# A change to a kernel

A Trainium2 kernel in Tile for eight cores. Each change is traced through the code before it is run; then its result is given, and at the end why.

## The inputs

From the reference program:

~~~python
D_MODEL = 1024
BATCH = 1
SEQ = 1024
DEPTH = 1
HEAD_DIM = 64
MIX_WIDTH = D_MODEL
ATTN_WIDTH = MIX_WIDTH // 2
FOURIER_WIDTH = MIX_WIDTH - ATTN_WIDTH
N_FOURIER_GROUPS = FOURIER_WIDTH // HEAD_DIM
N_Q_HEADS = ATTN_WIDTH // HEAD_DIM
Q_PER_KV = 4
N_KV_HEADS = N_Q_HEADS // Q_PER_KV
KV_WIDTH = N_KV_HEADS * HEAD_DIM
IN_PROJ_WIDTH = FOURIER_WIDTH + ATTN_WIDTH + 2 * KV_WIDTH
WINDOW = 128
BLOCK = 128
N_BUCKETS = 32
MAX_DISTANCE = 128
N_EXPERTS = 16
CAPACITY_FACTOR = 2
D_EXPERT = 1024
N_ADA = 6
EPS = 1e-6
kernel_name = "hybrid_fourier_window_gqa_ec_moe_block"
_drawn_inputs = setup_float32
def setup_float32(seed: int = 0) -> dict:
    key = jax.random.key(0)
    ks = jax.random.split(key, 18)
    f32 = jnp.float32
    nrm = lambda k, shape, s: jax.random.normal(k, shape, f32) * s
    L, D = DEPTH, D_MODEL
    return {
        "x": nrm(ks[0], (BATCH, SEQ, D), 1.0),
        "c": nrm(ks[1], (BATCH, D), 1.0),
        "rel_bias": nrm(ks[2], (N_BUCKETS, N_Q_HEADS), 0.5),
        "w_ada": nrm(ks[3], (L, D, N_ADA * D), 0.5 * D ** -0.5),
        "b_ada": nrm(ks[4], (L, N_ADA * D), 0.02),
        "norm_mix_g": 1.0 + nrm(ks[5], (L, D), 0.02),
        "norm_ffn_g": 1.0 + nrm(ks[6], (L, D), 0.02),
        "w_in": nrm(ks[7], (L, D, IN_PROJ_WIDTH), D ** -0.5),
        "w_fourier": nrm(ks[8], (L, N_FOURIER_GROUPS, HEAD_DIM, HEAD_DIM), HEAD_DIM ** -0.5),
        "b_fourier": nrm(ks[9], (L, N_FOURIER_GROUPS, HEAD_DIM), 0.02),
        "q_norm_g": 1.0 + nrm(ks[10], (L, HEAD_DIM), 0.02),
        "k_norm_g": 1.0 + nrm(ks[11], (L, HEAD_DIM), 0.02),
        "sink": nrm(ks[12], (L, N_Q_HEADS), 1.0),
        "w_out": nrm(ks[13], (L, MIX_WIDTH, D), MIX_WIDTH ** -0.5),
        "w_router": nrm(ks[14], (L, D, N_EXPERTS), D ** -0.5),
        "w_gate": nrm(ks[15], (L, N_EXPERTS, D, D_EXPERT), D ** -0.5),
        "w_up": nrm(ks[16], (L, N_EXPERTS, D, D_EXPERT), D ** -0.5),
        "w_down": nrm(ks[17], (L, N_EXPERTS, D_EXPERT, D), D_EXPERT ** -0.5),
    }
def setup_float32(seed=0):
    import zlib
    import numpy as np
    out = dict(_drawn_inputs(seed))
    spreads = {}
    factors = {'rel_bias': 4.848,
     'b_ada': 3.583,
     'norm_mix_g': 8.0,
     'norm_ffn_g': 8.0,
     'b_fourier': 8.0,
     'q_norm_g': 8.0,
     'k_norm_g': 8.0,
     'sink': 8.0}
    for name, (base, spread) in spreads.items():
        noise = np.random.default_rng([zlib.crc32(name.encode()), seed]).standard_normal(out[name].shape)
        drawn = base * np.exp(spread * noise) if base else spread * noise
        out[name] = __import__('jax').numpy.asarray(drawn.astype(out[name].dtype))
    for name, factor in factors.items():
        out[name] = (out[name] * factor).astype(out[name].dtype)
    return out
def setup_inputs():
    return {k: jnp.asarray(v).astype(jnp.bfloat16) for k, v in setup_float32(0).items()}
~~~

## The kernel

This version passes the check below. Parts that the changes do not touch are left out, as marked.

~~~python
import numpy as np
from concourse import bass, mybir
A = mybir.AluOpType
AF = mybir.ActivationFunctionType
AX = mybir.AxisListType
BF = mybir.dt.bfloat16
F16 = mybir.dt.float16
F32 = mybir.dt.float32
ALL8 = ("core_a", "core_b", "hbm")
NEG = -1e30
EPS = 1e-6
SYNC = mybir.DependencyInfo(mybir.DependencyClass.Sync, mybir.DependencyReason.DATA)
I32 = mybir.dt.int32
GROUP = [list(range(8))]
# ... lines 15 to 22 left out
def _constants():
# ... lines 24 to 26 left out
    cs = np.zeros((8, 128, 8, 256), np.float16)
# ... lines 28 to 33 left out
    dc = np.zeros((128, 256), np.float16)
    for h in range(2):
        s = slice(64 * h, 64 * h + 64)
        dc[s, s] = np.cos(a6) / 8
# ... lines 38 to 47 left out
    edge = np.zeros((8, 2), np.float32)
    edge[0, 0] = NEG
    edge[7, 1] = NEG
    return cs.reshape(8, 128, 2048), dc, onehot, edge
def kernel(tc, ins, outs):
# ... lines 53 to 55 left out
    cs_d = nc.inline_tensor(cs_np, name="dft_cs")
    dc_d = nc.inline_tensor(dc_np, name="dft_ch")
    oh_d = nc.inline_tensor(oh_np, name="bucket_onehot")
    edge_d = nc.inline_tensor(edge_np, name="edge_mask")
    scr = nc.dram_tensor("bias_rows", [8, 512], BF)
    V, S, G, T, Y = nc.vector, nc.scalar, nc.gpsimd, nc.tensor, nc.sync
    def after(later, earlier):
        tc.add_manual_dep(later.ins, earlier.ins.name, SYNC, reason="keep the DMA engines free for an exchange")
        return later
    order = tc.manual_schedule(engines={mybir.EngineType.PE, mybir.EngineType.SP})
    with tc.sbuf_pool(name="keep", bufs=1) as keep, tc.psum_pool(name="ps", bufs=4) as pp, \
            tc.psum_pool(name="pt", bufs=2) as ptt, tc.psum_pool(name="ph", bufs=2) as phh, order:
        def bank(dt=F32):
            return pp.tile([128, 512 if dt == F32 else 1024], dt, name="ps")
        def tbank(dt=F32):
            return ptt.tile([128, 512 if dt == F32 else 1024], dt, name="pt")
        def hbank(dt=F32):
            return phh.tile([128, 512 if dt == F32 else 1024], dt, name="ph")
        wg = [keep.tile([128, 8, 1024], BF, name=f"wg{e}") for e in range(2)]
        wu = [keep.tile([128, 8, 1024], BF, name="wu0"), None]
        xn_all = [keep.tile([128, 8, 256], F16, name=f"xn_all{c}") for c in range(4)]
        x1 = keep.tile([128, 1024], F32, name="x1")
        g2b = keep.tile([128, 1024], F32, name="g2b")
        aff_r = keep.tile([128, 8, 3], F32, name="aff_r")
# ... lines 80 to 90 stand in the diff
        ones16 = keep.tile([128, 8], F16, name="ones16")
        half16 = keep.tile([128, 1], F16, name="half16")
        code = keep.tile([128, 8, 2], I32, name="code")
        mod = mod_all[:].rearrange("p r j -> p (r j)")
        def diag_like(t, pattern_step, base, op, cm):
            V.memset(t[:], 1.0)
            G.affine_select(out=t[:], in_=t[:], compare_op=op, fill=0.0, base=base,
                            pattern=[[pattern_step, 128]], channel_multiplier=cm)
        one_cm = tc.sbuf_pool(name="one", bufs=1)
        rot_cm = tc.sbuf_pool(name="rot", bufs=3)
        with tc.collective(replica_groups=GROUP, shared_outs=[mod_all[:], u_all[:], aff_r[:]] + [t[:] for t in xn_all], sems=7) as cc, \
                one_cm as one, rot_cm as rot:
            c8 = one.tile([128, 8], BF, name="c8")
# ... lines 104 to 110 stand in the diff
            bada = one.tile([1, 768], BF, name="bada")
            S.dma_start(out=bada[:], in_=ins["b_ada"][:, :])
            rb = one.tile([33, 8], BF, name="rb")
            V.memset(rb[32:33], NEG)
            S.dma_start(out=rb[0:32], in_=ins["rel_bias"][:, :])
            oh = one.tile([33, 512], F16, name="oh")
            S.dma_start(out=oh[:], in_=oh_d[:, :])
# ... lines 118 to 123 stand in the diff
            S.dma_start(out=small[8:16], in_=ins["norm_ffn_g"][0].rearrange("(k p) -> k p", p=128))
            S.dma_start(out=small[16:20], in_=ins["b_fourier"][0].rearrange("(k g) d -> k (g d)", g=2))
            for row, name in ((20, "q_norm_g"), (21, "k_norm_g")):
                S.dma_start(out=small[row:row + 1].rearrange("o (h c) -> o h c", h=2), in_=ins[name][:, :].unsqueeze(1).to_broadcast([1, 2, 64]))
            brow = one.tile([8, 512], BF, name="brow")
            diag_like(id16, -1, 0, A.is_equal, 1)
# ... lines 130 to 142 stand in the diff
                S.activation(out=dst, in_=dst, func=AF.Exp, scale=-0.5)
            ce = one.tile([128, 8], F32, name="ce")
            V.tensor_scalar(out=ce[:], in0=c8[:], scalar1=-1.0, scalar2=80.0, op0=A.mult, op1=A.min)
            S.activation(out=ce[:], in_=ce[:], func=AF.Exp)
            V.tensor_scalar_add(ce[:], ce[:], 1.0)
# ... lines 148 to 195 stand in the diff
            xnT = one.tile([128, 8, 384], F16, name="xnT")
# ... lines 197 to 203 stand in the diff
                    tps = bank()
                    for i in range(4):
                        d = half * 4 + i
                        T.matmul(tps[:, i * 128:(i + 1) * 128], lhsT=xt[:, t, d * 128:(d + 1) * 128], rhs=dg[:, t], start=True, stop=True)
                    dst = xnT[:, half * 4:half * 4 + 4, t * 128:(t + 1) * 128]
                    if half == 0:
# ... lines 210 to 215 stand in the diff
                if d % 2:
                    S.activation(out=hT[:, d], in_=xnT[:, d], func=AF.Identity, scale=G1[:, d:d + 1], bias=mod[:, d:d + 1])
# ... lines 218 to 224 stand in the diff
            kss = one.tile([128, 14], F32, name="kss")
            kn = one.tile([128, 3, 128], F16, name="kn")
            kbank = [bank(), bank()]
            qps, ups = bank(), bank()
            for d in range(8):
# ... lines 230 to 275 stand in the diff
            yps = hbank()
            prs, lpss = {}, {}
# ... lines 278 to 288 stand in the diff
                prs[h] = rot.tile([128, 384], F16, name="pr", bufs=5)
                S.activation(out=prs[h][:], in_=lps[:, 0:384], func=AF.Exp, bias=nm[:, h:h + 1], accum_out=den[:, h:h + 1])
            def weigh(h):
                kv = h // 4
                lo = slice(64 * kv, 64 * kv + 64)
                ptp = tbank(F16)
                for t in range(3):
                    T.transpose(ptp[:, t * 128:(t + 1) * 128], prs[h][:, t * 128:(t + 1) * 128], id16[:])
                pT = rot.tile([128, 384], F16, name="pT", bufs=4)
# ... lines 298 to 304 left out
                    T.matmul(yps[:, h * 64:(h + 1) * 64], lhsT=pT[:, t * 128:(t + 1) * 128], rhs=v_sb[:, t, lo], start=(t == 0), stop=(t == 2))
            dbanks = {}
            def fourier(ct):
                if ct % 2 == 0:
                    dbanks[ct // 2] = hbank()
                dps = dbanks[ct // 2][:, (ct % 2) * 256:(ct % 2) * 256 + 256]
                for r in range(8):
                    T.matmul(dps, lhsT=u_all[:, r, ct * 128:(ct + 1) * 128], rhs=cs[:, r], start=(r == 0), stop=(r == 7))
# ... lines 313 to 321 stand in the diff
                    mix(h - 5, *held[h - 5])
                if h in (6, 7, 8, 9):
                    fourier(h - 6)
                if h == 1:
                    wout = one.tile([128, 8, 1024], BF, name="wout")
# ... lines 327 to 345 stand in the diff
            V.tensor_tensor(out=den[:], in0=den[:], in1=sk[:], op=A.add)
            V.reciprocal(den[:], den[:])
            ya = one.tile([128, 512], F16, name="ya")
            V.tensor_tensor(out=ya[:].rearrange("p (h c) -> p h c", h=8), in0=yps[:].rearrange("p (h c) -> p h c", h=8),
                            in1=den[:].unsqueeze(2).to_broadcast([128, 8, 64]), op=A.mult)
            fps = tbank()
            for ct in range(4):
                yfp = fps[:, ct * 128:(ct + 1) * 128]
                T.matmul(yfp, lhsT=ab[:, ct, 0:128], rhs=cu[:, ct, 0:128], start=True, stop=False)
                T.matmul(yfp, lhsT=ab[:, ct, 128:256], rhs=cu[:, ct, 128:256], start=False, stop=True)
            V.tensor_tensor(out=yT[:, 0:4], in0=fps[:].rearrange("p (a b) -> p a b", a=4), in1=vec[:, 16:20].unsqueeze(2).to_broadcast([128, 4, 128]), op=A.add)
            ytp = tbank(F16)
# ... lines 358 to 368 stand in the diff
            xn2T = one.tile([128, 1024], F16, name="xn2T")
            rps = hbank()
            def send(c):
                inc = cc.remote_dma_broadcast_einops(xn_all[c][:], x1h[:, c * 256:(c + 1) * 256], remote_sem=cc.sems[3 + c], repeat="R p c -> S p R c")
                cc.wait_inc(cc.sems[3 + c], inc, acquire=[xn_all[c][:]])
            def turn(c):
                for d in (2 * c, 2 * c + 1):
                    T.transpose(xtp[:, d * 128:(d + 1) * 128], x1h[:, d * 128:(d + 1) * 128], id16[:])
                if c % 2:
                    sl = slice((c - 1) * 256, (c + 1) * 256)
                    V.tensor_copy(xn2T[:, sl], xtp[:, sl])
            for c in range(4):
                sl = slice(c * 256, c * 256 + 256)
# ... lines 382 to 387 left out
                junk = rot.tile([128, 1024], BF, name="junk")
# ... lines 389 to 402 left out
            rmx = one.tile([128, 1], F32, name="rmx")
            rsum = one.tile([128, 1], F32, name="rsum")
            lg = one.tile([128, 16], F32, name="lg")
            aff = one.tile([128, 16], F32, name="aff")
            pay = one.tile([128, 8, 3], F32, name="pay")
            V.tensor_copy(pay[:, :, 2], ss2[:].to_broadcast([128, 8]))
            V.scalar_tensor_tensor(out=lg[:], in0=rps[:, 0:16], scalar=ss2[:], in1=rbase[:], op0=A.mult, op1=A.add)
            V.tensor_reduce(out=rmx[:], in_=lg[:], op=A.max, axis=AX.X)
# ... lines 411 to 426 stand in the diff
                for half in range(2):
                    aps = bank()
                    for i in range(4):
                        R = half * 4 + i
                        T.transpose(aps[:, i * 128:(i + 1) * 128], key1[:, R, e:e + 1].to_broadcast([128, 128]), id32[:])
                    if half:
                        S.copy(arow[e][:, half * 512:(half + 1) * 512], aps[:])
                    else:
# ... lines 435 to 482 stand in the diff
                    V.tensor_scalar(out=pick[:, J, e], in0=iota[:], scalar1=rank[:, e, J:J + 1], scalar2=aff_r[:, J, 2:3], op0=A.is_equal, op1=A.mult)
            xT = two.tile([128, 8, 256], F16, name="xT")
            gbank = [bank() for _ in range(4)]
            def gather(J, d):
                T.matmul(gbank[d // 2][:, (d % 2) * 256:(d % 2) * 256 + 256], lhsT=xn_all[d // 2][:, J, (d % 2) * 128:(d % 2) * 128 + 128],
                         rhs=pick[:, J].rearrange("p e s -> p (e s)"), start=(J == 0 and d % 2 == 0), stop=(J == 7), skip_group_check=True)
# ... lines 489 to 502 stand in the diff
                for i in range(4):
                    f = half * 4 + i
                    for d in range(8):
                        T.matmul(ps[:, i * 128:(i + 1) * 128], lhsT=w[e][:, d, f * 128:(f + 1) * 128], rhs=xT[:, d, e * 128:(e + 1) * 128], start=(d == 0), stop=(d == 7))
                return ps
            pT = [two.tile([128, 1024], BF, name=f"pickT{e}") for e in range(2)]
            for e in range(2):
                sgs = []
                for half in range(2):
                    gp = project(wg, e, half)
                    sg = rot2.tile([128, 512], F32, name="sg")
                    S.activation(out=sg[:], in_=gp[:], func=AF.Silu)
                    sgs.append(sg)
                for half in range(2):
                    rps2 = tbank()
                    for i in range(4):
# ... lines 519 to 572 stand in the diff
~~~

## The check

Each version is built for the chip and then run in the instruction-level simulator with its race detector on. The run must end, and the outputs must be finite and agree with the reference within bounds. A version can fail by a data race, a semaphore race, a deadlock, NaN or inf, wrong values, a read of memory that it has not written, or a refusal by the build. The simulator fills memory that was never written with NaN and refuses most reads of bytes that still belong to an earlier tile. Tile gives a tile its slot at its first write; tiles of one tag take their slots in the order in which the code first writes them, while other ready work may be reordered; a deadlock over slots is found when the kernel is built.

## Change 1, to the kernel above

~~~diff
--- before.py
+++ after.py
@@ -80,11 +80,11 @@
         mod_all = keep.tile([128, 8, 6], F32, name="mod_all")
         u_all = keep.tile([128, 8, 512], F16, name="u_all")
         G2 = keep.tile([128, 8], F32, name="G2")
+        mod16 = keep.tile([128, 48], F16, name="mod16")
         id16 = keep.tile([128, 128], F16, name="id16")
         idbf = keep.tile([128, 128], BF, name="idbf")
         id32 = keep.tile([128, 128], F32, name="id32")
         flip = keep.tile([128, 128], BF, name="flip")
-        ltm = keep.tile([128, 128], F16, name="ltm")
         iota = keep.tile([128, 128], F16, name="iota")
         pidx = keep.tile([128, 1], F32, name="pidx")
         eps = keep.tile([128, 1], F32, name="eps")
@@ -104,7 +104,7 @@
             S.dma_start(out=c8[:], in_=ins["c"][0].rearrange("(p k) -> p k", p=128))
             wada = one.tile([128, 8, 768], BF, name="wada")
             w_ada = ins["w_ada"][0].rearrange("(p k) e -> p k e", p=128)
-            for q in range(4):
+            for q in range(2):
                 Y.dma_start(out=wada[:, 2 * q:2 * q + 2], in_=w_ada[:, 2 * q:2 * q + 2])
             pid = Y.partition_id()
             S.preload_act_table_set("natural_log_exp_and_others")
@@ -118,6 +118,8 @@
             xt = one.tile([128, 3, 1024], BF, name="xt")
             for t, shift in ((1, 0), (0, 7), (2, 1)):
                 Y.dma_start(out=xt[:, t], in_=ins["x"][0, bass.ds(((pid + shift) % 8) * 128, 128), :])
+            for q in range(2, 4):
+                Y.dma_start(out=wada[:, 2 * q:2 * q + 2], in_=w_ada[:, 2 * q:2 * q + 2])
             small = one.tile([32, 128], BF, name="small")
             V.memset(small[:], 0.0)
             S.dma_start(out=small[0:8], in_=ins["norm_mix_g"][0].rearrange("(k p) -> k p", p=128))
@@ -130,13 +132,11 @@
             diag_like(idbf, -1, 0, A.is_equal, 1)
             diag_like(flip, 1, -127, A.is_equal, 1)
             diag_like(id32, -1, 0, A.is_equal, 1)
-            diag_like(ltm, 1, 0, A.is_gt, -1)
             G.iota(iota[:], pattern=[[1, 128]], base=0, channel_multiplier=0, allow_small_or_imprecise_dtypes=True)
             G.iota(pidx[:], pattern=[[0, 1]], base=0, channel_multiplier=1, allow_small_or_imprecise_dtypes=True)
             V.memset(ones16[:], 1.0)
             V.memset(half16[:], 0.5)
-            for R in range(8):
-                V.memset(code[:, R], 2 * (7 - R))
+            G.iota(code[:], pattern=[[-256, 8], [0, 2]], base=2046, channel_multiplier=-2)
             V.memset(eps[:], EPS)
             def rsqrt(dst, src, scale):
                 S.activation(out=dst, in_=src, func=AF.Ln, scale=scale, bias=eps[:])
@@ -148,48 +148,17 @@
             V.reciprocal(ce[:], ce[:])
             ca = one.tile([128, 8], F16, name="ca")
             V.tensor_tensor(out=ca[:], in0=ce[:], in1=c8[:], op=A.mult)
-            mps = hbank()
-            for k in range(8):
-                for j in range(6):
-                    T.matmul(mps[:, j:j + 1], lhsT=wada[:, k, j * 128:j * 128 + 128], rhs=ca[:, k:k + 1],
-                             start=(k == 0 and j == 0), stop=False, skip_group_check=True)
-            for j in range(6):
-                T.matmul(mps[:, j:j + 1], lhsT=bada[:, j * 128:j * 128 + 128], rhs=ones16[0:1, 0:1], start=False, stop=(j == 5), skip_group_check=True)
-            mod_me = one.tile([128, 6], F32, name="mod_me")
-            gate1 = V.tensor_copy(mod_me[:], mps[:, 0:6])
-            inc = cc.remote_dma_broadcast_einops(mod_all[:], mod_me[:], remote_sem=cc.sems[0], repeat="R p j -> S p R j")
-            cc.wait_inc(cc.sems[0], inc, acquire=[mod_all[:]])
             bps = tbank()
             T.matmul(bps[0:8, :], lhsT=rb[:], rhs=oh[:], start=True, stop=True)
             S.copy(brow[:], bps[0:8, :])
             Y.dma_start(out=scr[:, :], in_=brow[:])
-            win = one.tile([128, 8, 1280], BF, name="win")
-            w_in = ins["w_in"][0].rearrange("(k p) e -> p k e", p=128)
-            for q in range(4):
-                after(Y.dma_start(out=win[:, 2 * q:2 * q + 2], in_=w_in[:, 2 * q:2 * q + 2]), gate1)
-            bias = one.tile([128, 8, 384], BF, name="bias")
-            Y.dma_start(out=bias[:], in_=bass.AP(scr[:, :].tensor, 0, [[1, 128], [512, 8], [1, 384]]))
-            sink = one.tile([128, 8], BF, name="sink")
-            Y.dma_start(out=sink[:], in_=ins["sink"][0].partition_broadcast(128))
-            edge = one.tile([128, 2], F32, name="edge")
-            Y.dma_start(out=edge[:], in_=edge_d[bass.ds(pid, 1), :].to_broadcast([128, 2]))
-            dc = one.tile([128, 256], F16, name="dc")
-            Y.dma_start(out=dc[:], in_=dc_d[:, :])
-            wf = one.tile([128, 4, 128], BF, name="wf")
-            V.memset(wf[:], 0.0)
-            for h in range(2):
-                Y.dma_start(out=wf[64 * h:64 * h + 64, :, 64 * h:64 * h + 64],
-                            in_=ins["w_fourier"][0].rearrange("(k g) c d -> g c k d", g=2)[h])
-            wr = one.tile([128, 8, 16], BF, name="wr")
-            Y.dma_start(out=wr[:], in_=ins["w_router"][0].rearrange("(k p) e -> p k e", p=128))
-            cs = one.tile([128, 8, 256], F16, name="cs")
-            Y.dma_start(out=cs[:].rearrange("p k c -> p (k c)"), in_=cs_d[bass.ds(pid, 1), :, :].rearrange("o p c -> (o p) c"))
-            sps = tbank(BF)
-            T.transpose(sps[:, 0:32], small[:], idbf[0:32, 0:32])
-            vec = one.tile([128, 32], F32, name="vec")
-            V.tensor_copy(vec[:], sps[:, 0:32])
-            qk_g = one.tile([128, 1], F32, name="qk_g")
-            V.scalar_tensor_tensor(out=qk_g[:], in0=vec[:, 20:21], scalar=0.125, in1=vec[:, 21:22], op0=A.mult, op1=A.mult)
+            mps = hbank()
+            def modulate(ks):
+                for k in ks:
+                    for j in range(6):
+                        T.matmul(mps[:, j:j + 1], lhsT=wada[:, k, j * 128:j * 128 + 128], rhs=ca[:, k:k + 1],
+                                 start=(k == 0 and j == 0), stop=False, skip_group_check=True)
+            modulate(range(4))
             xss = one.tile([128, 3], F32, name="xss")
             xrs = one.tile([128, 3], F32, name="xrs")
             dg = one.tile([128, 3, 128], F16, name="dg")
@@ -197,7 +166,10 @@
             hT = one.tile([128, 8, 384], F16, name="hT")
             for t in (1, 0, 2):
                 junk = rot.tile([128, 1024], BF, name="junk")
-                S.activation(out=junk[:], in_=xt[:, t], func=AF.Square, accum_out=xss[:, t:t + 1])
+                if t:
+                    S.activation(out=junk[:], in_=xt[:, t], func=AF.Square, accum_out=xss[:, t:t + 1])
+                else:
+                    V.scalar_tensor_tensor(out=junk[:], in0=xt[:, t], scalar=1.0, in1=xt[:, t], op0=A.mult, op1=A.mult, accum_out=xss[:, t:t + 1])
                 rsqrt(xrs[:, t:t + 1], xss[:, t:t + 1], 1.0 / 1024)
                 V.tensor_scalar(out=dg[:, t], in0=id16[:], scalar1=xrs[:, t:t + 1], scalar2=None, op0=A.mult)
                 for half in range(2):
@@ -210,6 +182,49 @@
                         V.tensor_copy(dst, tps[:].rearrange("p (a b) -> p a b", a=4))
                     else:
                         S.copy(dst, tps[:].rearrange("p (a b) -> p a b", a=4))
+            modulate(range(4, 8))
+            for j in range(6):
+                T.matmul(mps[:, j:j + 1], lhsT=bada[:, j * 128:j * 128 + 128], rhs=ones16[0:1, 0:1], start=False, stop=(j == 5), skip_group_check=True)
+            mod_me = one.tile([128, 6], F32, name="mod_me")
+            gate1 = V.tensor_copy(mod_me[:], mps[:, 0:6])
+            inc = cc.remote_dma_broadcast_einops(mod_all[:], mod_me[:], remote_sem=cc.sems[0], repeat="R p j -> S p R j")
+            cc.wait_inc(cc.sems[0], inc, acquire=[mod_all[:]])
+            win = one.tile([128, 8, 1280], BF, name="win")
+            w_in = ins["w_in"][0].rearrange("(k p) e -> p k e", p=128)
+            dc = one.tile([128, 256], F16, name="dc")
+            Y.dma_start(out=dc[:], in_=dc_d[:, :])
+            wf = one.tile([128, 4, 128], BF, name="wf")
+            V.memset(wf[:], 0.0)
+            for h in range(2):
+                Y.dma_start(out=wf[64 * h:64 * h + 64, :, 64 * h:64 * h + 64],
+                            in_=ins["w_fourier"][0].rearrange("(k g) c d -> g c k d", g=2)[h])
+            Y.dma_start(out=win[:, :, 1024:1280], in_=w_in[:, :, 1024:1280])
+            Y.dma_start(out=win[:, 0:4, 512:1024], in_=w_in[:, 0:4, 512:1024])
+            after(Y.dma_start(out=win[:, 4:8, 512:1024], in_=w_in[:, 4:8, 512:1024]), gate1)
+            Y.dma_start(out=win[:, :, 0:512], in_=w_in[:, :, 0:512])
+            bias = one.tile([128, 8, 384], BF, name="bias")
+            Y.dma_start(out=bias[:], in_=bass.AP(scr[:, :].tensor, 0, [[1, 128], [512, 8], [1, 384]]))
+            sink = one.tile([128, 8], BF, name="sink")
+            Y.dma_start(out=sink[:], in_=ins["sink"][0].partition_broadcast(128))
+            edge = one.tile([128, 2], F32, name="edge")
+            Y.dma_start(out=edge[:], in_=edge_d[bass.ds(pid, 1), :].to_broadcast([128, 2]))
+            wr = one.tile([128, 8, 16], BF, name="wr")
+            Y.dma_start(out=wr[:], in_=ins["w_router"][0].rearrange("(k p) e -> p k e", p=128))
+            cs = one.tile([128, 8, 256], F16, name="cs")
+            Y.dma_start(out=cs[:].rearrange("p k c -> p (k c)"), in_=cs_d[bass.ds(pid, 1), :, :].rearrange("o p c -> (o p) c"))
+            sps = tbank(BF)
+            T.transpose(sps[:, 0:32], small[:], idbf[0:32, 0:32])
+            vec = one.tile([128, 32], F32, name="vec")
+            V.tensor_copy(vec[:], sps[:, 0:32])
+            qk_g = one.tile([128, 1], F32, name="qk_g")
+            V.scalar_tensor_tensor(out=qk_g[:], in0=vec[:, 20:21], scalar=0.125, in1=vec[:, 21:22], op0=A.mult, op1=A.mult)
+            ab = one.tile([128, 4, 256], F16, name="ab")
+            for ct in range(0, 4, 2):
+                fps = tbank()
+                for c in range(2):
+                    T.matmul(fps[:, c * 256:c * 256 + 128], lhsT=dc[:, 0:128], rhs=wf[:, ct + c], start=True, stop=True)
+                    T.matmul(fps[:, c * 256 + 128:c * 256 + 256], lhsT=dc[:, 128:256], rhs=wf[:, ct + c], start=True, stop=True)
+                V.tensor_copy(ab[:, ct:ct + 2].rearrange("p a b -> p (a b)"), fps[:])
             G1 = one.tile([128, 8], F32, name="G1")
             V.scalar_tensor_tensor(out=G1[:], in0=mod[:, 8:16], scalar=1.0, in1=vec[:, 0:8], op0=A.add, op1=A.mult)
             for d in range(8):
@@ -218,7 +233,6 @@
                 else:
                     V.tensor_scalar(out=hT[:, d], in0=xnT[:, d], scalar1=G1[:, d:d + 1], scalar2=mod[:, d:d + 1], op0=A.mult, op1=A.add)
             V.scalar_tensor_tensor(out=G2[:], in0=mod[:, 32:40], scalar=1.0, in1=vec[:, 8:16], op0=A.add, op1=A.mult)
-            mod16 = one.tile([128, 48], F16, name="mod16")
             V.tensor_copy(mod16[:], mod)
             v_sb = one.tile([128, 3, 128], F16, name="v_sb")
             kT = one.tile([128, 384], F16, name="kT")
@@ -230,46 +244,42 @@
                 for t in range(3):
                     T.matmul(kbank[t // 2][:, (t % 2) * 256:(t % 2) * 256 + 256], lhsT=hT[:, d, t * 128:(t + 1) * 128], rhs=win[:, d, 1024:1280],
                              start=(d == 0 and t != 1), stop=(d == 7), skip_group_check=True)
-                T.matmul(qps[:], lhsT=hT[:, d, 128:256], rhs=win[:, d, 512:1024], start=(d == 0), stop=(d == 7))
-                T.matmul(ups[:], lhsT=hT[:, d, 128:256], rhs=win[:, d, 0:512], start=(d == 0), stop=(d == 7))
             sqk = one.tile([128, 3, 128], F32, name="sqk")
             sqq = one.tile([128, 512], F32, name="sqq")
             u_me = one.tile([128, 512], F16, name="u_me")
             ksrc = [kbank[b][:].rearrange("p (t c) -> p t c", t=2) for b in range(2)]
             S.square(sqk[:, 0:2], ksrc[0][:, :, 0:128])
             S.square(sqk[:, 2:3], ksrc[1][:, 0:1, 0:128])
-            S.square(sqq[:], qps[:])
-            V.tensor_copy(u_me[:], ups[:])
             V.tensor_reduce(out=kss[:, 0:6], in_=sqk[:].rearrange("p t (h c) -> p (t h) c", c=64), op=A.add, axis=AX.X)
-            V.tensor_reduce(out=kss[:, 6:14], in_=sqq[:].rearrange("p (h c) -> p h c", h=8), op=A.add, axis=AX.X)
             rsqrt(kss[:, 0:6], kss[:, 0:6], 1.0 / 64)
-            rsqrt(kss[:, 6:14], kss[:, 6:14], 1.0 / 64)
-            inc = cc.remote_dma_broadcast_einops(u_all[:], u_me[:], remote_sem=cc.sems[1], repeat="R p c -> S p R c")
-            cc.wait_inc(cc.sems[1], inc, acquire=[u_all[:]])
             for b, n in ((0, 2), (1, 1)):
                 V.tensor_tensor(out=kn[:, 2 * b:2 * b + n].rearrange("p t (h c) -> p t h c", h=2), in0=ksrc[b][:, 0:n, 0:128].rearrange("p t (h c) -> p t h c", h=2),
                                 in1=kss[:, 4 * b:4 * b + 2 * n].rearrange("p (t h) -> p t h", t=n).unsqueeze(3).to_broadcast([128, n, 2, 64]), op=A.mult)
                 S.copy(v_sb[:, 2 * b:2 * b + n], ksrc[b][:, 0:n, 128:256])
+            for d in range(8):
+                T.matmul(qps[:], lhsT=hT[:, d, 128:256], rhs=win[:, d, 512:1024], start=(d == 0), stop=(d == 7))
+            S.square(sqq[:], qps[:])
+            V.tensor_reduce(out=kss[:, 6:14], in_=sqq[:].rearrange("p (h c) -> p h c", h=8), op=A.add, axis=AX.X)
+            rsqrt(kss[:, 6:14], kss[:, 6:14], 1.0 / 64)
+            V.tensor_scalar(out=bias[:, :, 0:128], in0=bias[:, :, 0:128], scalar1=edge[:, 0:1], scalar2=None, op0=A.add)
+            V.tensor_scalar(out=bias[:, :, 256:384], in0=bias[:, :, 256:384], scalar1=edge[:, 1:2], scalar2=None, op0=A.add)
             ktp = tbank(F16)
             for t in range(3):
                 T.transpose(ktp[:, t * 128:(t + 1) * 128], kn[:, t], id16[:])
             S.copy(kT[:], ktp[:, 0:384])
+            for d in range(8):
+                T.matmul(ups[:], lhsT=hT[:, d, 128:256], rhs=win[:, d, 0:512], start=(d == 0), stop=(d == 7))
             qpair = one.tile([128, 4, 2, 64], F16, name="qpair")
             V.tensor_tensor(out=qpair[:].rearrange("p i k c -> p k i c"), in0=qps[:].rearrange("p (k i c) -> p k i c", k=2, i=4),
                             in1=kss[:, 6:14].rearrange("p (k i) -> p k i", k=2).unsqueeze(3).to_broadcast([128, 2, 4, 64]), op=A.mult)
+            S.copy(u_me[:], ups[:])
+            inc = cc.remote_dma_broadcast_einops(u_all[:], u_me[:], remote_sem=cc.sems[1], repeat="R p c -> S p R c")
+            cc.wait_inc(cc.sems[1], inc, acquire=[u_all[:]])
             qT = one.tile([128, 4, 128], F16, name="qT")
             qtp = tbank(F16)
             for i in range(4):
                 T.transpose(qtp[:, i * 128:(i + 1) * 128], qpair[:, i].rearrange("p k c -> p (k c)"), id16[:])
             V.tensor_scalar(out=qT[:], in0=qtp[:, 0:512].rearrange("p (i q) -> p i q", i=4), scalar1=qk_g[:], scalar2=None, op0=A.mult)
-            V.tensor_scalar(out=bias[:, :, 0:128], in0=bias[:, :, 0:128], scalar1=edge[:, 0:1], scalar2=None, op0=A.add)
-            V.tensor_scalar(out=bias[:, :, 256:384], in0=bias[:, :, 256:384], scalar1=edge[:, 1:2], scalar2=None, op0=A.add)
-            ab = one.tile([128, 4, 256], F16, name="ab")
-            for ct in range(4):
-                fps = tbank()
-                T.matmul(fps[:, 0:128], lhsT=dc[:, 0:128], rhs=wf[:, ct], start=True, stop=True)
-                T.matmul(fps[:, 128:256], lhsT=dc[:, 128:256], rhs=wf[:, ct], start=True, stop=True)
-                S.copy(ab[:, ct], fps[:, 0:256])
             mx = one.tile([128, 8], F32, name="mx")
             nm = one.tile([128, 8], F32, name="nm")
             den = one.tile([128, 8], F32, name="den")
@@ -278,11 +288,13 @@
             yT = one.tile([128, 8, 128], F16, name="yT")
             cu = one.tile([128, 4, 256], F16, name="cu")
             gates = {}
+            def spread(h):
+                lpss[h] = bank()
+                T.matmul(lpss[h][:, 0:384], lhsT=flip[:], rhs=bias[:, h], start=True, stop=False)
             def logits(h):
                 kv, i = h // 4, h % 4
                 lo = slice(64 * kv, 64 * kv + 64)
-                lps = bank()
-                T.matmul(lps[:, 0:384], lhsT=flip[:], rhs=bias[:, h], start=True, stop=False)
+                lps = lpss.pop(h)
                 T.matmul(lps[:, 0:384], lhsT=qT[lo, i], rhs=kT[lo, :], start=False, stop=True)
                 gates[h] = V.tensor_reduce(out=mx[:, h:h + 1], in_=lps[:, 0:384], op=A.max, axis=AX.X)
                 V.tensor_scalar(out=nm[:, h:h + 1], in0=mx[:, h:h + 1], scalar1=sink[:, h:h + 1], scalar2=-1.0, op0=A.max, op1=A.mult)
@@ -313,9 +325,13 @@
                 if ct % 2:
                     S.copy(cu[:, ct - 1:ct + 1], dbanks[ct // 2][:].rearrange("p (a b) -> p a b", a=2))
             held = {}
+            for h in range(2):
+                spread(h)
             for h in range(13):
                 if h < 8:
                     logits(h)
+                if h + 2 < 8:
+                    spread(h + 2)
                 if 0 <= h - 3 < 8:
                     held[h - 3] = weigh(h - 3)
                 if 0 <= h - 5 < 8:
@@ -327,19 +343,22 @@
                     w_out = ins["w_out"][0].rearrange("(k p) e -> p k e", p=128)
                     for q in range(4):
                         after(Y.dma_start(out=wout[:, 2 * q:2 * q + 2], in_=w_out[:, 2 * q:2 * q + 2]), gates[0])
-                    gsrc = ins["w_gate"][0, 0].rearrange("(k p) f -> p k f", p=128)
-                    for q in range(4):
-                        after(Y.dma_start(out=wg[0][:, 2 * q:2 * q + 2], in_=gsrc[:, 2 * q:2 * q + 2]), gates[0])
             g1b = one.tile([128, 1024], F32, name="g1b")
-            for dst, base in ((g1b, 16), (g2b, 40)):
+            def across(dst, base, copy):
                 for half in range(2):
                     gps = bank()
                     for i in range(4):
                         col = base + half * 4 + i
                         T.matmul(gps[:, i * 128:(i + 1) * 128], lhsT=mod16[:, col:col + 1].to_broadcast([128, 128]), rhs=id16[:], start=True, stop=True)
-                    S.copy(dst[:, half * 512:(half + 1) * 512], gps[:])
+                    copy(dst[:, half * 512:(half + 1) * 512], gps[:])
+            across(g1b, 16, S.copy)
             wrs = one.tile([128, 8, 16], F16, name="wrs")
             V.tensor_tensor(out=wrs[:], in0=wr[:], in1=G2[:].unsqueeze(2).to_broadcast([128, 8, 16]), op=A.mult)
+            bps2 = tbank()
+            for d in range(8):
+                T.matmul(bps2[:, 0:16], lhsT=mod16[:, 24 + d:25 + d].to_broadcast([128, 128]), rhs=wr[:, d], start=(d == 0), stop=(d == 7))
+            rbase = one.tile([128, 16], F32, name="rbase")
+            V.tensor_copy(rbase[:], bps2[:, 0:16])
             sk = one.tile([128, 8], F32, name="sk")
             V.tensor_tensor(out=sk[:], in0=sink[:], in1=nm[:], op=A.add)
             S.activation(out=sk[:], in_=sk[:], func=AF.Exp)
@@ -358,11 +377,6 @@
             for i in range(4):
                 T.transpose(ytp[:, i * 128:(i + 1) * 128], ya[:, i * 128:(i + 1) * 128], id16[:])
             S.copy(yT[:, 4:8], ytp[:, 0:512].rearrange("p (i q) -> p i q", i=4))
-            bps2 = hbank()
-            for d in range(8):
-                T.matmul(bps2[:, 0:16], lhsT=mod16[:, 24 + d:25 + d].to_broadcast([128, 128]), rhs=wr[:, d], start=(d == 0), stop=(d == 7))
-            rbase = one.tile([128, 16], F32, name="rbase")
-            V.tensor_copy(rbase[:], bps2[:, 0:16])
             xss2 = one.tile([128, 4], F32, name="xss2")
             x1h = one.tile([128, 1024], F16, name="x1h")
             xtp = tbank(F16)
@@ -411,16 +425,17 @@
             V.tensor_scalar(out=rmx[:], in0=rmx[:], scalar1=-1.0, scalar2=None, op0=A.mult)
             S.activation(out=aff[:], in_=lg[:], func=AF.Exp, bias=rmx[:], accum_out=rsum[:])
             V.reciprocal(rsum[:], rsum[:])
-            V.tensor_scalar(out=pay[:, :, 0:2], in0=aff[:].rearrange("p (s e) -> p s e", s=8), scalar1=rsum[:], scalar2=1e-30, op0=A.mult, op1=A.max)
+            V.tensor_scalar(out=pay[:, :, 0:2], in0=aff[:].rearrange("p (s e) -> p s e", s=8), scalar1=rsum[:], scalar2=2.0 ** -27, op0=A.mult, op1=A.max)
             inc = cc.remote_dma_broadcast_einops(aff_r[:], pay[:], remote_sem=cc.sems[2], rearrange="R p S e -> S p R e")
             cc.wait_inc(cc.sems[2], inc, acquire=[aff_r[:]])
             send(2)
             send(3)
         with tc.sbuf_pool(name="two", bufs=1, reuse_waits="tile") as two, tc.sbuf_pool(name="rot2", bufs=3, reuse_waits="tile") as rot2:
-            masks = [two.tile([128, 1024], F16, name=f"mask{i}") for i in range(8)]
+            masks = [two.tile([128, 1024], F16, name=f"mask{i}") for i in range(10)]
             key = two.tile([128, 8, 2], F32, name="key")
             key1 = two.tile([128, 8, 2], F32, name="key1")
-            V.scalar_tensor_tensor(out=key[:].bitcast(I32), in0=aff_r[:, :, 0:2].bitcast(I32), scalar=-16, in1=code[:], op0=A.bitwise_and, op1=A.bitwise_or)
+            V.tensor_scalar(out=key1[:].bitcast(I32), in0=aff_r[:, :, 0:2].bitcast(I32), scalar1=3, scalar2=0x7FFFF800, op0=A.logical_shift_left, op1=A.bitwise_and)
+            V.tensor_tensor(out=key[:].bitcast(I32), in0=key1[:].bitcast(I32), in1=code[:], op=A.bitwise_or)
             V.tensor_single_scalar(out=key1[:].bitcast(I32), in_=key[:].bitcast(I32), scalar=1, op=A.bitwise_or)
             arow = [two.tile([128, 1024], F32, name=f"arow{e}") for e in range(2)]
             for e in range(2):
@@ -435,48 +450,49 @@
                         gate3 = V.tensor_copy(arow[e][:, half * 512:(half + 1) * 512], aps[:])
             wd = [two.tile([128, 8, 1024], BF, name=f"wd{e}") for e in range(2)]
             wu[1] = two.tile([128, 8, 1024], BF, name="wu1")
-            for w, name, e in ((wu, "w_up", 0), (wg, "w_gate", 1), (wu, "w_up", 1)):
+            for w, name, e in ((wg, "w_gate", 0), (wu, "w_up", 0), (wg, "w_gate", 1), (wu, "w_up", 1)):
                 src = ins[name][0, e].rearrange("(k p) f -> p k f", p=128)
                 for q in range(4):
                     after(Y.dma_start(out=w[e][:, 2 * q:2 * q + 2], in_=src[:, 2 * q:2 * q + 2]), gate3)
-            for c in range(4):
+            widths = (256, 256, 256, 128, 128)
+            cols = [slice(sum(widths[:c]), sum(widths[:c + 1])) for c in range(5)]
+            for sl in cols:
                 for e in range(2):
                     src = ins["w_down"][0, e].rearrange("(k p) f -> p k f", p=128)
-                    Y.dma_start(out=wd[e][:, :, c * 256:(c + 1) * 256], in_=src[:, :, c * 256:(c + 1) * 256])
+                    Y.dma_start(out=wd[e][:, :, sl], in_=src[:, :, sl])
             rkp = hbank()
             first = True
             def count(lhs, col, weight):
                 nonlocal first
                 T.matmul(rkp[:, col:col + 1], lhsT=lhs, rhs=weight, start=first, stop=False, skip_group_check=True)
                 first = False
-            n_sign = 3
-            tiles = []
-            for i in range(5):
-                for e in range(2):
-                    tiles.append((e, i, False))
-                    if i < n_sign:
-                        tiles.append((e, 7 - i, True))
-            eqs = [two.tile([128, 8, 128], F16, name=f"eq{e}") for e in range(2)]
-            turns = {True: 0, False: 0}
-            for R in range(8):
-                G.tensor_scalar(out=eqs[1][:, R], in0=arow[1][:, R * 128:(R + 1) * 128], scalar1=key1[:, R, 1:2], scalar2=None, op0=A.is_equal)
-            G.tensor_tensor(out=eqs[1][:], in0=eqs[1][:], in1=ltm[:].unsqueeze(1).to_broadcast([128, 8, 128]), op=A.mult)
-            for e, R, signs in tiles:
-                m = masks[turns[signs] % 4 + (4 if signs else 0)]
-                turns[signs] += 1
-                if signs:
+            warm = tbank()
+            def keep_warm():
+                T.matmul(warm[:], lhsT=idbf[:], rhs=idbf[:].unsqueeze(1).to_broadcast([128, 4, 128]), start=True, stop=True)
+            split = (["V", "S", "V", "S", "V", "V", "S", "V"], ["V", "S", "V", "P", "V", "S", "V", "S"])
+            tiles = [(e, R) for e in range(2) for R in range(8)]
+            turns = {"V": 0, "S": 0, "P": 0}
+            base_of = {"V": 0, "S": 4, "P": 8}
+            depth = {"V": 4, "S": 4, "P": 2}
+            made = []
+            for e, R in tiles:
+                w = split[e][R]
+                m = masks[base_of[w] + turns[w] % depth[w]]
+                turns[w] += 1
+                if w == "S":
                     S.activation(out=m[:], in_=arow[e][:], func=AF.Sign, scale=-1.0, bias=key[:, R, e:e + 1])
                 else:
-                    V.tensor_scalar(out=m[:], in0=arow[e][:], scalar1=key[:, R, e:e + 1], scalar2=None, op0=A.is_lt)
+                    (V if w == "V" else G).tensor_scalar(out=m[:], in0=arow[e][:], scalar1=key[:, R, e:e + 1], scalar2=None, op0=A.is_lt)
                 for J in range(8):
-                    count(m[:, J * 128:(J + 1) * 128], e * 8 + J, half16[:] if signs else ones16[:, 0:1])
-            for R in range(8):
-                V.scalar_tensor_tensor(out=eqs[0][:, R], in0=arow[0][:, R * 128:(R + 1) * 128], scalar=key1[:, R, 0:1], in1=ltm[:], op0=A.is_equal, op1=A.mult)
+                    count(m[:, J * 128:(J + 1) * 128], e * 8 + J, half16[:] if w == "S" else ones16[:, 0:1])
+                keep_warm()
+            rank = two.tile([128, 2, 8], F32, name="rank")
             for e in range(2):
-                for J in range(8):
-                    count(eqs[e][:, J], e * 8 + J, ones16[:, 0:1])
-            rank = two.tile([128, 2, 8], F32, name="rank")
-            V.tensor_scalar(out=rank[:].rearrange("p e j -> p (e j)"), in0=rkp[:, 0:16], scalar1=64.0 * n_sign, scalar2=None, op0=A.add)
+                V.tensor_scalar(out=rank[:, e], in0=rkp[:, e * 8:e * 8 + 8], scalar1=64.0 * split[e].count("S"), scalar2=None, op0=A.add)
+            wt = two.tile([128, 8, 2], F16, name="wt")
+            rinv = two.tile([128, 8], F32, name="rinv")
+            V.reciprocal(rinv[:], aff_r[:, :, 2])
+            V.tensor_tensor(out=wt[:], in0=aff_r[:, :, 0:2], in1=rinv[:].unsqueeze(2).to_broadcast([128, 8, 2]), op=A.mult)
             pick = two.tile([128, 8, 2, 128], F16, name="pick")
             for J in range(8):
                 for e in range(2):
@@ -489,14 +505,22 @@
             for J in range(6):
                 for d in range(8):
                     gather(J, d)
-            for d in range(8):
-                gather(6, d)
-                gather(7, d)
-                src = gbank[d // 2][:, (d % 2) * 256:(d % 2) * 256 + 256]
-                if d % 2:
-                    S.activation(out=xT[:, d], in_=src, func=AF.Identity, scale=G2[:, d:d + 1], bias=mod[:, 24 + d:25 + d])
-                else:
-                    V.tensor_scalar(out=xT[:, d], in0=src, scalar1=G2[:, d:d + 1], scalar2=mod[:, 24 + d:25 + d], op0=A.mult, op1=A.add)
+            for b in range(4):
+                for d in (2 * b, 2 * b + 1):
+                    gather(6, d)
+                    gather(7, d)
+                for d in (2 * b, 2 * b + 1):
+                    src = gbank[b][:, (d % 2) * 256:(d % 2) * 256 + 256]
+                    if d % 2:
+                        S.activation(out=xT[:, d], in_=src, func=AF.Identity, scale=G2[:, d:d + 1], bias=mod[:, 24 + d:25 + d])
+                    else:
+                        V.tensor_scalar(out=xT[:, d], in0=src, scalar1=G2[:, d:d + 1], scalar2=mod[:, 24 + d:25 + d], op0=A.mult, op1=A.add)
+            wps = hbank()
+            for e in range(2):
+                for J in range(8):
+                    T.matmul(wps[:, e:e + 1], lhsT=pick[:, J, e], rhs=wt[:, J, e:e + 1], start=(e == 0 and J == 0), stop=(J == 7), skip_group_check=True)
+            wsl = two.tile([128, 2], F32, name="wsl")
+            V.tensor_copy(wsl[:], wps[:, 0:2])
             act = [two.tile([128, 8, 128], BF, name=f"act{e}") for e in range(2)]
             def project(w, e, half):
                 ps = bank()
@@ -519,54 +543,68 @@
                         J = half * 4 + i
                         T.transpose(rps2[:, i * 128:(i + 1) * 128], rank[:, e, J:J + 1].to_broadcast([128, 128]), id32[:])
                     sl = slice(half * 512, half * 512 + 512)
-                    V.scalar_tensor_tensor(out=pT[e][:, sl], in0=rps2[:], scalar=pidx[:], in1=arow[e][:, sl], op0=A.is_equal, op1=A.mult)
+                    V.tensor_scalar(out=pT[e][:, sl], in0=rps2[:], scalar1=pidx[:], scalar2=None, op0=A.is_equal)
                 for half in range(2):
                     up = project(wu, e, half)
                     V.tensor_tensor(out=act[e][:, half * 4:half * 4 + 4].rearrange("p a b -> p (a b)"), in0=sgs[half][:], in1=up[:], op=A.mult)
-            recv = keep.tile([128, 4, 8, 256], BF, name="wg0")
-            out_all = keep.tile([128, 4, 8, 256], BF, name="wu0")
-            parts = {}
-            with tc.collective(replica_groups=GROUP, shared_outs=[recv[:], out_all[:]], sems=8) as cc:
+            across(g2b, 40, S.copy)
+            n_c = len(cols)
+            recv_t = keep.tile([128, 8192], BF, name="wg0")
+            out_t = keep.tile([128, 8192], BF, name="wu0")
+            recvs = [recv_t[:, 8 * sl.start:8 * sl.stop].rearrange("p (r c) -> p r c", r=8) for sl in cols]
+            out_all = [out_t[:, 8 * sl.start:8 * sl.stop].rearrange("p (r c) -> p r c", r=8) for sl in cols]
+            with tc.collective(replica_groups=GROUP, shared_outs=recvs + out_all, sems=2 * n_c) as cc:
                 def down(c):
-                    sl = slice(c * 256, c * 256 + 256)
+                    sl, w = cols[c], widths[c]
                     yp = bank()
                     ysb = rot2.tile([128, 2, 256], BF, name="ysb")
                     for e in range(2):
                         for f in range(8):
-                            T.matmul(yp[:, e * 256:(e + 1) * 256], lhsT=act[e][:, f], rhs=wd[e][:, f, sl], start=(f == 0), stop=(f == 7))
-                    S.copy(ysb[:, 0], yp[:, 0:256])
-                    V.tensor_copy(ysb[:, 1], yp[:, 256:512])
-                    part = two.tile([128, 8, 256], BF, name=f"part{c}")
-                    for jj in range(4):
+                            T.matmul(yp[:, e * w:(e + 1) * w], lhsT=act[e][:, f], rhs=wd[e][:, f, sl], start=(f == 0), stop=(f == 7))
+                    S.activation(out=ysb[:, 0, 0:w], in_=yp[:, 0:w], func=AF.Copy, scale=wsl[:, 0:1])
+                    V.tensor_scalar(out=ysb[:, 1, 0:w], in0=yp[:, w:2 * w], scalar1=wsl[:, 1:2], scalar2=None, op0=A.mult)
+                    part = two.tile([128, 8, w], BF, name=f"part{c}")
+                    per = 512 // w
+                    for jj in range(8 // per):
                         pps = bank() if jj % 2 else tbank()
-                        for k in range(2):
-                            J = jj * 2 + k
+                        for k in range(per):
+                            J = jj * per + k
                             for e in range(2):
-                                T.matmul(pps[:, k * 256:(k + 1) * 256], lhsT=pT[e][:, J * 128:(J + 1) * 128], rhs=ysb[:, e], start=(e == 0), stop=(e == 1))
-                        dst = part[:, 2 * jj:2 * jj + 2].rearrange("p a b -> p (a b)")
-                        if jj % 2:
+                                T.matmul(pps[:, k * w:(k + 1) * w], lhsT=pT[e][:, J * 128:(J + 1) * 128], rhs=ysb[:, e, 0:w], start=(e == 0), stop=(e == 1))
+                        dst = part[:, per * jj:per * jj + per].rearrange("p a b -> p (a b)")
+                        if jj % 4 == 1:
+                            V.tensor_copy(dst, pps[:])
+                        else:
                             S.copy(dst, pps[:])
-                        else:
-                            V.tensor_copy(dst, pps[:])
-                    inc = cc.remote_dma_broadcast_einops(recv[:, c], part[:], remote_sem=cc.sems[c], rearrange="R p S c -> S p R c")
-                    cc.wait_inc(cc.sems[c], inc, acquire=[recv[:, c]])
-                def finish(c):
-                    sl = slice(c * 256, c * 256 + 256)
-                    fps = hbank()
-                    for R in range(8):
-                        T.matmul(fps[:, 0:256], lhsT=idbf[:], rhs=recv[:, c, R], start=(R == 0), stop=(R == 7))
+                    inc = cc.remote_dma_broadcast_einops(recvs[c], part[:], remote_sem=cc.sems[c], rearrange="R p S c -> S p R c")
+                    cc.wait_inc(cc.sems[c], inc, acquire=[recvs[c]])
+                def finish(c, on_pe):
+                    sl, w = cols[c], widths[c]
                     tmp = rot2.tile([128, 256], F32, name="tmp")
                     fin = rot2.tile([128, 256], BF, name="fin")
-                    V.tensor_tensor(out=tmp[:], in0=fps[:, 0:256], in1=g2b[:, sl], op=A.mult)
-                    V.tensor_tensor(out=fin[:], in0=tmp[:], in1=x1[:, sl], op=A.add)
-                    inc = cc.remote_dma_broadcast_einops(out_all[:, c], fin[:], remote_sem=cc.sems[4 + c], repeat="R p c -> S p R c")
-                    cc.wait_inc(cc.sems[4 + c], inc, acquire=[out_all[:, c]])
-                    Y.dma_start(out=out[0].rearrange("(r p) c -> p r c", p=128)[:, :, sl], in_=out_all[:, c])
+                    if on_pe:
+                        fps = hbank()
+                        for R in range(8):
+                            T.matmul(fps[:, 0:w], lhsT=idbf[:], rhs=recvs[c][:, R], start=(R == 0), stop=(R == 7))
+                        total = fps[:, 0:w]
+                    else:
+                        half = rot2.tile([128, 4, 256], F32, name="half")
+                        V.tensor_tensor(out=half[:, :, 0:w], in0=recvs[c][:, 0:4], in1=recvs[c][:, 4:8], op=A.add)
+                        V.tensor_tensor(out=half[:, 0:2, 0:w], in0=half[:, 0:2, 0:w], in1=half[:, 2:4, 0:w], op=A.add)
+                        V.tensor_tensor(out=half[:, 0, 0:w], in0=half[:, 0, 0:w], in1=half[:, 1, 0:w], op=A.add)
+                        total = half[:, 0, 0:w]
+                    V.tensor_tensor(out=tmp[:, 0:w], in0=total, in1=g2b[:, sl], op=A.mult)
+                    V.tensor_tensor(out=fin[:, 0:w], in0=tmp[:, 0:w], in1=x1[:, sl], op=A.add)
+                    inc = cc.remote_dma_broadcast_einops(out_all[c], fin[:, 0:w], remote_sem=cc.sems[n_c + c], repeat="R p c -> S p R c")
+                    cc.wait_inc(cc.sems[n_c + c], inc, acquire=[out_all[c]])
+                    Y.dma_start(out=out[0].rearrange("(r p) c -> p r c", p=128)[:, :, sl], in_=out_all[c])
                 down(0)
                 down(1)
-                finish(0)
+                finish(0, False)
                 down(2)
-                finish(1)
+                finish(1, False)
                 down(3)
-                finish(2)
-                finish(3)
+                finish(2, False)
+                down(4)
+                finish(3, True)
+                finish(4, True)
~~~

### Trace

1. Hunks in order.
 - `keep`: `mod16` (96 B) moves in from `one`; `ltm` (256 B) goes.
 - `wada` loads are split around the `xt` loads.
 - `code` becomes one `G.iota`.
 - The `mps` matmuls split into `modulate(range(4))` and `modulate(range(4, 8))`, around the x transposes.
 - The t = 0 square moves to V.
 - `win` is loaded by columns; `ab` is formed earlier, two per `tbank()`.
 - The k, q and u projections are separated.
 - `spread(h)` fills logit banks two ahead.
 - `bps2` moves from `hbank` to `tbank`; `g2b` is formed late.
 - Keys use a shift; `masks` grow 8 to 10; `eqs` go; `keep_warm` takes a `tbank`.
 - New `wt`, `rinv`, `wsl`; `pT` becomes 0/1.
 - Output columns split into five, ten semaphores; a new `half` tile in `rot2`.

2. Modulation. Does the split disturb accumulation in `mps`? `start=(k == 0 and j == 0)` clears the bank's bits once; columns 1 to 5 then overwrite and set their own bits, and k = 1 to 7 add. The transposes between the halves write `bank()` tiles, a different tag and so different banks. `bada` and `ones16` are added last, then `gate1` copies. `wada` rows 4 to 7 are issued on SP after `xt`, and neither waits on `mps`, so no cycle forms. The last users of `mod16` read it from `keep`, written by `V.tensor_copy(mod16[:], mod)` first.

3. `win` columns. Readers take 1024:1280, 512:1024 and 0:512 over d = 0..7. The writes cover 1024:1280 for all d, 512:1024 as 0:4 plus 4:8, and 0:512 for all d. Every byte has a writer before its reader. Only one load is given a dependency on `gate1`, whose `wada` inputs SP issued earlier.

4. Logit banks. `ps` has 4 slots: `kbank` twice, `qps`, `ups`, then `spread(0)` takes the slot of `kbank[0]`, freed by the square, `kn` and `v_sb` reads. At trip h = 2, `spread(4)` needs the slot of logits 0, freed by its Exp. That Exp writes `prs[0]`, one of 5 buffers, so it does not wait. For h = 5, `spread(7)` needs Exp 3, again among the first five `pr`. Exp 5 needs `weigh(0)`, issued at h = 3. No circular wait. The `spread` matmul has `start=True, stop=False`, and the q·k matmul adds to the same 384 columns; nothing else writes that bank between.

5. `ph` slots. `mps`, `yps` (h = 5), `dbanks[0]` (h = 6) in the slot of `mps`, `dbanks[1]` (h = 8) after the `cu` copy issued at h = 7. `bps2` no longer competes. The order closes.

6. Keys. `pay` is clamped at 2^-27, bits 0x32000000; shifted left 3 and masked with 0x7FFFF800 this is 0x10000000. A value of 1.0, 0x3F800000, gives 0x7C000000, below the infinity pattern 0x7F800000. So keys stay finite, positive and monotone. The Trainium skill's page on DVE scalar operands says raw-bit shifts and ANDs are exact on the lane. `code` runs from 2046 (R = 0, p = 0) to 2046 - 1792 - 254 = 0, in even steps, and fits the 11 cleared bits. `key1` sets bit 0, so keys are distinct and no comparison is equal.

7. Counts. A V or P mask adds the number greater. An S mask adds half of (greater minus less) = greater - 64. Each expert's `split` has three "S", and the constant is 64·3 = 192 for both. So the removed `eqs` are not needed. V makes 9 masks on 4 buffers, S 6 on 4, P 1 on 2; those are pool tiles with tracked reads. GpSimd reads only SBUF there.

8. Weights. `pick` still carries `aff_r[:, J, 2:3]`; `wt` is affinity over that factor, so `wps` sums to the affinity per slot, with one start for the bank and separate columns. `wsl` then scales `ysb`. `pT` without the affinity is therefore consistent.

9. Space in the second phase. `rot2` has `bufs=3`, and `half = rot2.tile([128, 4, 256], F32, name="half")` is 4096 B per partition, so 12288 B for the tag. Does it fit? In bytes, padded to 32:
 - `keep`: `wg0`, `wg1`, `wu0` 49152; `xn_all` 16384; `x1`, `g2b` 8192; `u_all` 8192; `aff_r` 96, `mod_all` 192, `G2` 32, `mod16` 96; `id16`, `idbf`, `id32`, `flip`, `iota` 1536; `pidx`, `eps`, `ones16`, `half16` 128; `code` 64. Sum 84064. `recv_t` and `out_t` reuse the names `wg0` and `wu0`, adding nothing.
 - `two`: `masks` 20480; keys 128; `arow` 8192; `wd` 32768; `wu1` 16384; `rank` 64; `wt`, `rinv`, `wsl` 96; `pick` 4096; `xT` 4096; `act` 4096; `pickT` 4096; parts 4096·3 + 2048·2 = 16384. Sum 110880.
 - `rot2`: `sg` 6144, `ysb` 3072, `tmp` 3072, `fin` 1536, `half` 12288. Sum 26112.
 Total 84064 + 110880 + 26112 = 221056 B.

10. The Trainium skill's SBUF page gives 224 KiB active per partition less a 16 KiB descriptor scratch, about 208 KiB usable, 212992 B. The total is over by 8064 B. The same sum for the version before: `keep` 84224, `two` 110784, `rot2` 13824, together 208832, under by about 4,000. That resolves the earlier pass. Could another allocation shrink to make room? `eqs` (4096) went but two more masks (4096) came; the parts are equal in size; `ltm` gives 256 against 96. Nothing offsets the 12288. `one` and `rot` have closed by then, and their space is already not counted. Left-out tiles could only raise the sum.

11. Remaining places. `recvs` slices cover 8·1024 = 8192 elements, exactly the tile. Semaphores are indexed to 4 + 5 = 9 of ten. `down` with w = 128 uses `per` = 4 and two `pps` banks, in bounds. `finish` adds in place at identical addresses, which is elementwise safe.

12. Weighing. Ordering, accumulation, keys and ranks close by the printed lines. The space sum does not: `half` in three buffers takes the second phase about 8 KiB past the usable partition. That is certain on every schedule and is met while building. The remaining doubt is whether the allocator reserves the full scratch; against the bare 224 KiB it would fit. The forecast is a refusal for lack of space.

Verdict before the run: the build refuses it (chance of passing: 27 in 100).

### Result

The version was refused by the build.

~~~text
ValueError: Not enough space for pool "rot2" with 25.5 kb per partition, max_allocated=0 in MemoryType.SB. There was 17.46875 kb per partition left
Pool allocated at kernel.py:483
~~~

## Trying a fix

Step 9 found this fault: its `rot2` sum of 26112 B is the 25.5 kb refused, 12288 B of it the new `half`. The 17.46875 kb left is 17888 B, 8224 B short. One buffer for `half` saves 8192 B, so 32 B more must go, here from `tmp`.

~~~diff
--- before.py
+++ after.py
@@ -581,5 +581,5 @@
                 def finish(c, on_pe):
                     sl, w = cols[c], widths[c]
-                    tmp = rot2.tile([128, 256], F32, name="tmp")
+                    tmp = rot2.tile([128, 256], F32, name="tmp", bufs=2)
                     fin = rot2.tile([128, 256], BF, name="fin")
                     if on_pe:
@@ -589,5 +589,5 @@
                         total = fps[:, 0:w]
                     else:
-                        half = rot2.tile([128, 4, 256], F32, name="half")
+                        half = rot2.tile([128, 4, 256], F32, name="half", bufs=1)
                         V.tensor_tensor(out=half[:, :, 0:w], in0=recvs[c][:, 0:4], in1=recvs[c][:, 4:8], op=A.add)
                         V.tensor_tensor(out=half[:, 0:2, 0:w], in0=half[:, 0:2, 0:w], in1=half[:, 2:4, 0:w], op=A.add)
~~~

`rot2` becomes 6144 + 3072 + 2048 + 1536 + 4096 = 16896 B, or 16.5 kb, which is 992 B under the space left. `half` and `tmp` are written and read only by the vector engine within one `finish`, so fewer buffers close no cycle over slots. The remaining risk is a second fault that the refusal hid, in the reordered projections, the new keys or the five-column exchange; the trace of those places held. Chance of passing: 76 in 100.

The patched version passed the check.

The run confirms that `bufs=1` on `half` and `bufs=2` on `tmp` together make `rot2` fit; neither was tried alone, and the patched version was not run on a chip. The patch cures the fault. It gives up buffering of `half` across `finish` calls and one of the three `tmp` buffers, so a later `finish` may wait for an earlier one's vector work. The five column groups stay.

## Why change 1 failed

The deciding rule comes from the language's pool rule: a tag costs its number of buffers times its largest tile, and a tile without its own `bufs` takes the pool's. All tags of a pool must fit in what the pools still open leave. Before the change `rot2` had no `half`; its four tags needed 13824 B, which fitted.

On a chip. The build refuses this version, so no program exists and nothing reaches a chip.

The trace in hindsight. Step 9 decided it. Step 10's "over by 8064 B" is false: the shortage is 8224 B. The printed tiles do add up to the stated 194944 B for `keep` plus `two`, but if the limit were exactly 212992 B, the message would imply 195104. The 160 B between them cannot be placed from the printed lines.

The closing doubt in step 12 about the descriptor scratch is settled: the space left agrees with about 208 KiB usable, not a bare 224 KiB. The ordering, key and rank lines are unchanged in the patched version, and its pass showed no fault in them.

To carry over. When a change adds a tag to a pool or enlarges one, multiply the size of its largest tile by its buffer count, which is the pool's unless the tile gives its own `bufs`, and add up the pool in bytes against what the pools still open leave.
